# Reordering the denominator matmuls and the denominator-row update against the state update in the mLSTM head loop

A Trainium2 kernel in raw Bass, reviewed for correctness before it was run.

## The reference

~~~python
import jax, jax.numpy as jnp
from jax import lax
import numpy as np
D_MODEL = 1024
BATCH = 1
SEQ = 512
DEPTH = 1
DEC_BATCH = 8
DEC_SEQ = 4
PAST_LEN = 4096
PAGE_SIZE = 128
D_MIX = D_MODEL
D_CONV = D_MIX // 2
CONV_GROUPS = 8
CONV_W = 3
D_MLSTM = D_MIX - D_CONV
MLSTM_HEADS = 4
MLSTM_DH = D_MLSTM // MLSTM_HEADS
MLSTM_CHUNK = 64
D_IN = 3 * D_CONV + 4 * D_MLSTM + 2 * MLSTM_HEADS
PEER_HEADS = 8
PEER_NKEYS = 128
PEER_NEXP = PEER_NKEYS * PEER_NKEYS
PEER_DKEY = 256
PEER_DHALF = PEER_DKEY // 2
PEER_TOPK = 16
PEER_BLOCK = 256
EPS = 1e-6
kernel_name = "hybrid_conv_mlstm_peer_adaln_step"
def group_rmsnorm(x, n_groups, g):
    shp = x.shape
    xf = x.astype(jnp.float32).reshape(shp[:-1] + (n_groups, shp[-1] // n_groups))
    y = xf * lax.rsqrt(jnp.mean(xf * xf, axis=-1, keepdims=True) + EPS)
    return (y.reshape(shp) * g).astype(x.dtype)
def rmsnorm(x, g):
    return group_rmsnorm(x, 1, g)
def mlstm_chunk(carry, inp):
    C, n, m = carry
    q, k, v, li, lf = inp
    L = q.shape[2]
    b = jnp.cumsum(lf, axis=-1)
    a = b + m[..., None]
    causal = jnp.tril(jnp.ones((L, L), dtype=bool))
    dmat = jnp.where(causal, b[..., :, None] - b[..., None, :] + li[..., None, :], -jnp.inf)
    mt = jnp.maximum(a, jnp.max(dmat, axis=-1))
    w_inter = jnp.exp(a - mt)
    s = jnp.einsum('bhtd,bhsd->bhts', q, k) * jnp.exp(dmat - mt[..., None])
    num = w_inter[..., None] * jnp.einsum('bhtk,bhkv->bhtv', q, C) + jnp.einsum('bhts,bhsv->bhtv', s, v)
    den = w_inter * jnp.einsum('bhtk,bhk->bht', q, n) + jnp.sum(s, axis=-1)
    h = num / jnp.maximum(jnp.abs(den), jnp.exp(-mt))[..., None]
    bl = b[..., -1]
    gl = bl[..., None] - b + li
    m_new = jnp.maximum(bl + m, jnp.max(gl, axis=-1))
    w_old = jnp.exp(bl + m - m_new)
    w_s = jnp.exp(gl - m_new[..., None])
    C_new = w_old[..., None, None] * C + jnp.einsum('bhs,bhsk,bhsv->bhkv', w_s, k, v)
    n_new = w_old[..., None] * n + jnp.einsum('bhs,bhsk->bhk', w_s, k)
    return (C_new, n_new, m_new), h
def mlstm_sequence(q, k, v, li, lf, state):
    L = q.shape[2]
    chunk = MLSTM_CHUNK if (L % MLSTM_CHUNK == 0) else L
    if chunk == L:
        return mlstm_chunk(state, (q, k, v, li, lf))
    nc = L // chunk
    def to_chunks(t):
        t = t.reshape(t.shape[:2] + (nc, chunk) + t.shape[3:])
        return jnp.moveaxis(t, 2, 0)
    xs = (to_chunks(q), to_chunks(k), to_chunks(v), to_chunks(li), to_chunks(lf))
    new_state, hs = lax.scan(mlstm_chunk, state, xs)
    hs = jnp.moveaxis(hs, 0, 2)
    return new_state, hs.reshape(hs.shape[:2] + (L, hs.shape[-1]))
def token_mixer(h, conv_state, C0, n0, m0, w_in, w_conv, b_i, b_f, g_conv, g_mlstm, w_out):
    bsz, L, _ = h.shape
    z = h @ w_in
    sizes = [D_CONV] * 3 + [D_MLSTM] * 4 + [MLSTM_HEADS] * 2
    splits = [int(s) for s in np.cumsum(sizes)[:-1]]
    xc, bg, cg, q, k, v, o, ig, fg = jnp.split(z, splits, axis=-1)
    u = cg * xc
    full = jnp.concatenate([conv_state.astype(u.dtype), u], axis=1)
    conv = w_conv[0] * full[:, 0:L]
    for j in range(1, CONV_W):
        conv = conv + w_conv[j] * full[:, j:j + L]
    y_conv = bg * conv
    new_conv = full[:, L:]
    def heads(t):
        return t.reshape(bsz, L, MLSTM_HEADS, MLSTM_DH).transpose(0, 2, 1, 3).astype(jnp.float32)
    qh = heads(q)
    kh = heads(k) * (MLSTM_DH ** -0.5)
    vh = heads(v)
    li = (ig + b_i).astype(jnp.float32).transpose(0, 2, 1)
    lf = jax.nn.log_sigmoid((fg + b_f).astype(jnp.float32)).transpose(0, 2, 1)
    state = (C0.astype(jnp.float32), n0.astype(jnp.float32), m0.astype(jnp.float32))
    (Cn, nn_, mn), hm = mlstm_sequence(qh, kh, vh, li, lf, state)
    hm = hm.transpose(0, 2, 1, 3).reshape(bsz, L, D_MLSTM)
    hm = jax.nn.sigmoid(o.astype(jnp.float32)) * hm
    y_m = group_rmsnorm(hm, MLSTM_HEADS, g_mlstm).astype(h.dtype)
    y = jnp.concatenate([group_rmsnorm(y_conv, CONV_GROUPS, g_conv), y_m], axis=-1) @ w_out
    return y, new_conv, Cn, nn_, mn
def peer(h, w_pq, sub_keys, u_tab, v_tab):
    bsz, L, D = h.shape
    T = bsz * L
    nb = -(-T // PEER_BLOCK)
    xf = jnp.pad(h.reshape(T, D), ((0, nb * PEER_BLOCK - T), (0, 0))).reshape(nb, PEER_BLOCK, D)
    def block(xb):
        q = (xb @ w_pq).reshape(PEER_BLOCK, PEER_HEADS, 2, PEER_DHALF).astype(jnp.float32)
        s = jnp.einsum('thpd,phnd->thpn', q, sub_keys.astype(jnp.float32))
        s1, i1 = lax.top_k(s[:, :, 0], PEER_TOPK)
        s2, i2 = lax.top_k(s[:, :, 1], PEER_TOPK)
        cand = (s1[..., :, None] + s2[..., None, :]).reshape(PEER_BLOCK, PEER_HEADS, PEER_TOPK * PEER_TOPK)
        cidx = (i1[..., :, None] * PEER_NKEYS + i2[..., None, :]).reshape(PEER_BLOCK, PEER_HEADS, PEER_TOPK * PEER_TOPK)
        top, pos = lax.top_k(cand, PEER_TOPK)
        eidx = jnp.take_along_axis(cidx, pos, axis=-1)
        gate = jax.nn.softmax(top, axis=-1)
        a = jnp.einsum('thkd,td->thk', u_tab[eidx], xb).astype(jnp.float32)
        act = (jax.nn.gelu(a) * gate).astype(xb.dtype)
        return jnp.einsum('thk,thkd->td', act, v_tab[eidx])
    out = lax.map(block, xf).reshape(nb * PEER_BLOCK, D)[:T]
    return out.reshape(bsz, L, D)
def run_stack(x, c, st_conv, st_C, st_n, st_m, w_mod, b_mod, g_mix, w_in, w_conv, b_i, b_f,
              g_conv, g_mlstm, w_out, g_ffn, w_pq, sub_keys, u_tab, v_tab, g_final):
    convs, Cs, ns, ms = [], [], [], []
    for l in range(DEPTH):
        mod = jax.nn.silu(c) @ w_mod[l] + b_mod[l]
        sh1, sc1, gt1, sh2, sc2, gt2 = jnp.split(mod[:, None, :], 6, axis=-1)
        h = rmsnorm(x, g_mix[l]) * (1 + sc1) + sh1
        mix, cv, Cn, nn_, mn = token_mixer(h, st_conv[l], st_C[l], st_n[l], st_m[l], w_in[l], w_conv[l],
                                         b_i[l], b_f[l], g_conv[l], g_mlstm[l], w_out[l])
        x = x + gt1 * mix
        h = rmsnorm(x, g_ffn[l]) * (1 + sc2) + sh2
        x = x + gt2 * peer(h, w_pq[l], sub_keys[l], u_tab[l], v_tab[l])
        convs.append(cv); Cs.append(Cn); ns.append(nn_); ms.append(mn)
    return rmsnorm(x, g_final), jnp.stack(convs), jnp.stack(Cs), jnp.stack(ns), jnp.stack(ms)
def setup_inputs(seed: int = 0) -> dict:
    key = jax.random.key(seed)
    ks = jax.random.split(key, 32)
    nrm = jax.random.normal
    f32 = jnp.float32
    D = D_MODEL
    return {
        "x_prompt": nrm(ks[0], (BATCH, SEQ, D), f32),
        "x_sample": nrm(ks[1], (DEC_BATCH, DEC_SEQ, D), f32),
        "c_prompt": nrm(ks[2], (BATCH, D), f32),
        "c_sample": nrm(ks[3], (DEC_BATCH, D), f32),
        "state_conv": 0.5 * nrm(ks[4], (DEPTH, DEC_BATCH, CONV_W - 1, D_CONV), f32),
        "state_mlstm_C": 0.1 * nrm(ks[5], (DEPTH, DEC_BATCH, MLSTM_HEADS, MLSTM_DH, MLSTM_DH), f32),
        "state_mlstm_n": 0.1 * nrm(ks[6], (DEPTH, DEC_BATCH, MLSTM_HEADS, MLSTM_DH), f32),
        "state_mlstm_m": 0.5 * nrm(ks[7], (DEPTH, DEC_BATCH, MLSTM_HEADS), f32),
        "w_mod": 0.5 * D ** -0.5 * nrm(ks[8], (DEPTH, D, 6 * D), f32),
        "b_mod": 0.02 * nrm(ks[9], (DEPTH, 6 * D), f32),
        "g_mix": 1.0 + 0.02 * nrm(ks[10], (DEPTH, D), f32),
        "w_in": D ** -0.5 * nrm(ks[11], (DEPTH, D, D_IN), f32),
        "w_conv": CONV_W ** -0.5 * nrm(ks[12], (DEPTH, CONV_W, D_CONV), f32),
        "b_i": 0.1 * nrm(ks[13], (DEPTH, MLSTM_HEADS), f32),
        "b_f": jnp.linspace(3.0, 6.0, MLSTM_HEADS, dtype=f32)[None, :] + 0.1 * nrm(ks[14], (DEPTH, MLSTM_HEADS), f32),
        "g_conv": 1.0 + 0.02 * nrm(ks[15], (DEPTH, D_CONV), f32),
        "g_mlstm": 1.0 + 0.02 * nrm(ks[16], (DEPTH, D_MLSTM), f32),
        "w_out": D_MIX ** -0.5 * nrm(ks[17], (DEPTH, D_MIX, D), f32),
        "g_ffn": 1.0 + 0.02 * nrm(ks[18], (DEPTH, D), f32),
        "w_pq": D ** -0.5 * nrm(ks[19], (DEPTH, D, PEER_HEADS * PEER_DKEY), f32),
        "sub_keys": PEER_DHALF ** -0.5 * nrm(ks[20], (DEPTH, 2, PEER_HEADS, PEER_NKEYS, PEER_DHALF), f32),
        "u_tab": D ** -0.5 * nrm(ks[21], (DEPTH, PEER_NEXP, D), f32),
        "v_tab": nrm(ks[22], (DEPTH, PEER_NEXP, D), f32),
        "g_final": 1.0 + 0.02 * nrm(ks[23], (D,), f32),
    }
def reference(x_prompt, x_sample, c_prompt, c_sample, state_conv, state_mlstm_C, state_mlstm_n, state_mlstm_m,
              w_mod, b_mod, g_mix, w_in, w_conv, b_i, b_f, g_conv, g_mlstm, w_out, g_ffn, w_pq, sub_keys,
              u_tab, v_tab, g_final):
    weights = (w_mod, b_mod, g_mix, w_in, w_conv, b_i, b_f, g_conv, g_mlstm, w_out, g_ffn, w_pq, sub_keys,
               u_tab, v_tab, g_final)
    bp = x_prompt.shape[0]
    z_conv = jnp.zeros((DEPTH, bp, CONV_W - 1, D_CONV), x_prompt.dtype)
    z_C = jnp.zeros((DEPTH, bp, MLSTM_HEADS, MLSTM_DH, MLSTM_DH), jnp.float32)
    z_n = jnp.zeros((DEPTH, bp, MLSTM_HEADS, MLSTM_DH), jnp.float32)
    z_m = jnp.zeros((DEPTH, bp, MLSTM_HEADS), jnp.float32)
    y_prompt, conv_p, C_p, n_p, m_p = run_stack(x_prompt, c_prompt, z_conv, z_C, z_n, z_m, *weights)
    y_sample, conv_s, C_s, n_s, m_s = run_stack(x_sample, c_sample, state_conv, state_mlstm_C, state_mlstm_n,
                                                state_mlstm_m, *weights)
    return (y_prompt, y_sample, conv_p, C_p, n_p, m_p, conv_s, C_s, n_s, m_s)
_drawn_inputs = setup_inputs
def setup_inputs(seed=0):
    import zlib
    import numpy as np
    out = dict(_drawn_inputs(seed))
    spreads = {}
    factors = {'g_conv': 50.509, 'g_mlstm': 50.652, 'g_final': 25.113, 'g_ffn': 14.475}
    for name, (base, spread) in spreads.items():
        noise = np.random.default_rng([zlib.crc32(name.encode()), seed]).standard_normal(out[name].shape)
        drawn = base * np.exp(spread * noise) if base else spread * noise
        out[name] = __import__('jax').numpy.asarray(drawn.astype(out[name].dtype))
    for name, factor in factors.items():
        out[name] = (out[name] * factor).astype(out[name].dtype)
    return out
~~~

## The kernel before

This version passed the check below.

Parts that the change does not touch are left out, as marked.

~~~python
from contextlib import ExitStack
import concourse.bass as bass
from concourse import mybir
F32 = mybir.dt.float32
F32R = mybir.dt.float32r
U32 = mybir.dt.uint32
ALU = mybir.AluOpType
ACT = mybir.ActivationFunctionType
AXX = mybir.AxisListType.X
P = 128
D = 1024
KT = D // P
TP = 512
NB, NL = 8, 4
TS = NB * NL
T = TP + TS
HF = T // 2
NH = 4
DH = 128
DC = 512
CT = DC // P
NSEQ = 1 + NB
PH, PK = 8, 16
NKEY = 128
HP = 2 * PH
GC = 256
NMOD = 6 * D // GC
NIN = 1 + 7 * 512 // GC
NOUT = D // GC
NPQ = HP * NKEY // GC
NW = NMOD + NIN + NOUT + NPQ
NM1 = 2 * D // GC
RAW = 4
GR = 32 + NH
LOWEST = -3.0e38
BIG = 1.0e30
VEC = {}
# ... lines 38 to 42 left out
NVEC = _at
EOFF = [0, 512, 896, 1152]
EW = 1280
NCH = NKEY
GRP = 8
NT = 2 * NCH
STILES = [0, 128, 256, 384, T - P]
NST = len(STILES)
TB = 32
NTB = T // TB
STEP_TOK = TB // 4
Q_EXP = 12
Q_GATE = Q_EXP + 1
def build(nc, a, o):
    with ExitStack() as ctx:
        base, top = 17408, 229344
        ctx.enter_context(nc.sbuf_tensor("arena", [P, (top - 16512) // 4 - 8], F32))
        def at(name, shape, offset, dt=F32):
            n = 4
            for s in shape[1:]:
                n *= s
            assert base <= offset and offset + n <= top and offset % 32 == 0, (name, offset, n)
            return nc.alloc_sbuf_tensor_at(name, shape, dt, offset=offset)
        pos = [base]
# ... lines 67 to 88 left out
        rs = keep("rs", [P, T])
        fsel = keep("fsel", [P, CT + NH, GR])
        dsel = keep("dsel", [P, NH, GR])
        R0 = pos[0]
        RAW_AT = R0
        SPL_AT = RAW_AT + 32768
        H_AT = SPL_AT + 32768
        Z_AT = H_AT + 34816
        C_AT = Z_AT + 34816
        TAIL = C_AT + 17408 + 8224 + 768
# ... lines 99 to 125 left out
        bsel = at("bsel", [8, CT, P], TAIL + 6 * 2176 + 256)
        bselr = at("bselr", [GR, NH, P], TAIL + 6 * 2176 + 256 + 2048, F32R)
        mrow = at("mrow", [NSEQ, 2, GC], Z_AT)
        grp = at("grp", [GR, T], C_AT + 17408)
        drow = at("drow", [GR, T], C_AT + 17408 + 2176)
        erow = at("erow", [GR, T], C_AT + 17408 + 2 * 2176)
        grHi = at("grHi", [GR, T], C_AT + 17408 + 2 * 2176, F32R)
        grLo = at("grLo", [GR, T], C_AT + 17408 + 3 * 2176, F32R)
        mp = [H_AT]
        def mix(name, shape, dt=F32):
# ... lines 136 to 144 left out
        vw = mix("vw", [P, NH, DH + 1])
        er = mix("er", [P, EW + TS])
        vsw = mix("vsw", [TS, DH])
        vsm = mix("vsm", [TS, NB, DH])
# ... lines 149 to 155 left out
        qwi = mix("qwi", [P, NH, TS])
        qn = mix("qn", [P, NH, TS])
        wib = mix("wib", [P, NH, TS + NB])
        mb = at("mb", [P, NH, T], C_AT + 8704)
# ... lines 160 to 201 left out
        ga_dram = nc.dram_tensor("gelu_scratch", (NCH, P, T), F32, kind="Internal").ap()
        gt_dram = nc.dram_tensor("gate_scratch", (NCH // 4, P, NTB, 4 * TB), F32, kind="Internal").ap()
        ps = ctx.enter_context(nc.psum_tensor("ps", [P, 8, 512], F32))
# ... lines 205 to 212 left out
        def sem(name):
            return ctx.enter_context(nc.semaphore(name))
# ... lines 215 to 257 left out
        s_num = sem("numerator_done")
        s_den = sem("denominator_done")
        s_drow = sem("denominator_rows_ready")
        s_dsq = sem("denominator_term_ready")
# ... lines 262 to 326 left out
        def _(sp):
# ... lines 328 to 374 left out
            for n in range(NMOD + NIN + NOUT + 2, NW):
                load(n)
            def table(n, j, wait=True):
                if wait:
                    sp.wait_ge(s_tlo, n - RAW + 1)
                sp.dma_start(tab[:, j], a["tab"][bass.ds(n, 1)].rearrange("a p (k e) -> p (a k) e", k=KT)).then_inc(s_tab[j], 16)
            def gelu_back(c, j, wait=True):
                if wait:
                    sp.wait_ge(s_a32, c - 3)
                sp.dma_start(gin[:, j], ga_dram[bass.ds(c, 1)].rearrange("a p t -> p (a t)")).then_inc(s_gin[j], 16)
            def gates_back(q, slot, wait=True):
                if wait:
                    sp.wait_ge(s_a32, 4 * q - 4)
                sp.dma_start(gt[:, slot], gt_dram[bass.ds(q, 1)].rearrange("a p b (c t) -> p (a b) c t", c=4)).then_inc(s_gt[slot], 16)
            sp.wait_ge(s_out, 160)
            for j in range(RAW):
                table(j, j, wait=False)
            QD = Q_GATE + NTB
            with sp.Fori(1, QD) as i:
# ... lines 394 to 398 left out
            for s in s_gas:
                sp.wait_ge(s, 16 * (1 + 2 * QD - 2))
            gates_back(0, 0, wait=False)
            gelu_back(0, 0, wait=False)
            gelu_back(1, 1, wait=False)
            table(4 * QD + 5, 1)
            gates_back(1, 1, wait=False)
            gelu_back(2, 2, wait=False)
            gelu_back(3, 3, wait=False)
            table(4 * QD + 6, 2)
            gelu_back(4, 0)
# ... lines 410 to 436 left out
        def _(pool):
# ... lines 438 to 441 left out
            pool.memset(bmask[:], 1.0)
            pool.iota(iota[:], [[1, P]], base=0, channel_multiplier=0, allow_small_or_imprecise_dtypes=True)
            pool.memset(bsel[:], 1.0)
            link(pool.memset(sel[:], 0.0))
# ... lines 446 to 490 left out
        def _(pe):
            mm = nc.tensor.matmul
            def square_sum(r):
                pe.wait_ge(s_ssq, KT * (r + 1))
                for h in range(2):
                    last = mm(ps[:, 4 + h, 0:HF], ones[:], rs[:, h * HF:(h + 1) * HF], start=True, stop=True)
                last.then_inc(s_nrm, 1)
            def project(g0, ng, made=None, one=False):
                def granule(g, slot, units, n, first_wait, fresh=False):
                    pe.wait_ge(s_whi, g + 1)
                    pe.wait_ge(s_wlo, g + 1)
                    for u in range(units):
# ... lines 503 to 505 left out
                        for k in range(KT):
                            if fresh and u == 0:
                                pe.wait_ge(s_hlo, made + k + 1)
                            hi = wHi[:, slot, k, u * P:(u + 1) * P]
                            lo = wLo[:, slot, k, u * P:(u + 1) * P]
                            for w, x, first, end in ((lo, hHi, k == 0, False), (hi, hHi, False, False),
                                                     (hi, hLo, False, k == KT - 1)):
                                for h in range(2):
                                    last = mm(ps[:, s + h, 0:HF], w, x[:, k, h * HF:(h + 1) * HF],
                                              start=first, stop=end)
                        last.then_inc(s_pj, 1)
                    pe.wait_ge(s_pj, n + units)
                    pe.sem_inc(s_wfree, 1)
                if one:
                    granule(g0, 0, 1, 0, False, True)
                else:
                    if made is not None:
                        granule(g0, g0 % 2, 2, 2 * g0 - 1, True, True)
                        granule(g0 + 1, (g0 + 1) % 2, 2, 2 * g0 + 1, True)
                        g0, ng = g0 + 2, ng - 2
                    with pe.Fori(0, ng // 2) as i:
                        for q in range(2):
                            granule(2 * i + (g0 + q), (g0 + q) % 2, 2, 4 * i + (2 * (g0 + q) - 1), True)
            pe.sem_inc(s_gmm, 2)
            pe.sem_inc(s_modt, 2)
            pe.wait_ge(s_const, 2)
            pe.wait_ge(s_silu, 1)
            def mod_rows(n, j, landed):
                pe.wait_ge(s_raw[j], 16 * landed)
                pe.wait_ge(s_modr, n + 1)
                for k in range(KT):
                    last = mm(ps[0:NSEQ, j % 2, 0:GC], cT[:, k, :], raw[:, j, k, :], start=(k == 0), stop=(k == KT - 1))
                last.then_inc(s_modp, 1)
            def mod_columns(n, j, bank=7, n0=NM1):
                pe.wait_ge(s_modr, n + 3)
                for u in range(2):
                    last = mm(ps[:, bank, bass.ds(2 * NSEQ * (n - n0) + NSEQ * u, NSEQ)], mrow[:, j % 2, u * P:(u + 1) * P],
                              ident[0:NSEQ, 0:NSEQ], start=True, stop=True)
                last.then_inc(s_modt, 1)
            for n in range(NM1):
# ... lines 546 to 554 left out
                    p = NM1 + 2 + j
                    mod_rows(RAW * i + (NM1 + j), p % RAW, i + (p // RAW + 1))
                    mod_columns(RAW * i + (NM1 + j - 1), (j - 1) % RAW)
            for n in range(NMOD - RAW + 1, NMOD + 1):
                if n < NMOD:
                    mod_rows(n, (n + 2) % RAW, (n + 2) // RAW + 1)
                mod_columns(n - 1, (n - 1) % RAW)
            project(0, 1, 0, one=True)
            project(1, NIN - 1)
            pe.wait_ge(s_rows, 1)
            pe.wait_ge(s_rowx, 1)
            for h in range(NH):
                if h >= 2:
                    pe.wait_ge(s_bce, h - 1)
                for i in range(2):
                    last = mm(ps[:, 4 + 2 * (h % 2) + i, 0:HF], sel[:, h, :], row_m[:, i * HF:(i + 1) * HF],
                              start=True, stop=True)
                last.then_inc(s_bc, 1)
            pe.wait_ge(s_ev, 2 * NIN - 1 + 1)
            for h in range(NH):
                last = mm(ps[:, 3, 40 * h:40 * h + TS + NB], sel[:, h, :], small[:, 10:50], start=True, stop=True)
            last.then_inc(s_bc, 1)
            for w, src in enumerate((row_r, row_li)):
                for i in range(NH + 1):
                    n = P if i < NH else TS
                    c = (w * (NH + 1) + i) * NH
                    last = nc.tensor.transpose(ps[0:n, 0, c:c + NH], src[0:NH, i * P:i * P + n], ident[0:NH, 0:NH])
            last.then_inc(s_col, 1)
            def group_sum(n, conv, head, banks):
                pe.wait_ge(s_gsq, n + 1)
                parts = [(i, slot) for i, slot in ((conv, 0), (None if head is None else CT + head, 1)) if i is not None]
                for i, slot in parts:
                    for q in range(2):
                        last = mm(ps[0:GR, banks[q], 0:HF], fsel[:, i, :], sq[:, slot, q * HF:(q + 1) * HF],
                                  start=(i == parts[0][0]), stop=(i == parts[-1][0]))
                last.then_inc(s_gst, 1)
            for h in range(NH):
                if h == 0:
                    pe.wait_ge(s_colc, 1)
                else:
                    pe.wait_ge(s_stb, h)
                for i in range(NH):
                    nc.tensor.transpose(ps[:, 0, i * P:(i + 1) * P], zk[:, h, i * P:(i + 1) * P], ident[:])
                    nc.tensor.transpose(ps[:, 1, i * P:(i + 1) * P], zv[:, h, i * P:(i + 1) * P], ident[:])
                nc.tensor.transpose(ps[0:TS, 2, 0:P], zk[:, h, TP:T], ident[:])
                nc.tensor.transpose(ps[0:TS, 2, P:2 * P], zv[:, h, TP:T], ident[:]).then_inc(s_tok, 1)
                if h == 0:
                    pe.wait_ge(s_bce, NH + 1)
                else:
                    pe.wait_ge(s_stc, h)
                for i, (b, c) in enumerate(((3, 0), (4, 0), (5, 0), (4, 384))):
                    mm(ps[:, b, c:c + TP - i * P], zk[:, h, i * P:(i + 1) * P], zq[:, h, i * P:TP], start=True, stop=True)
                mm(ps[0:TS, 5, 256:256 + TS], zk[:, h, TP:T], zq[:, h, TP:T], start=True, stop=True).then_inc(s_sp, 1)
                pe.wait_ge(s_tokc, h + 1)
                group_sum(h, h, h - 1 if h else None, (0, 1))
                pe.wait_ge(s_p, h + 1)
                for i in range(NH):
                    mm(ps[:, 6, i * P:TP], vtok[:, i, :], er[:, EOFF[i]:EOFF[i] + TP - i * P],
                       start=(i == 0), stop=(i == NH - 1))
                pe.wait_ge(s_c0, 16 * (h + 1))
                pe.wait_ge(s_qn, 1)
                for b in range(NB):
                    mm(ps[:, 2, 256 + b * NL:256 + (b + 1) * NL], csb[:, b, :], qwi[:, h, b * NL:(b + 1) * NL],
                       start=(b == 0), stop=False)
                mm(ps[:, 2, 256:256 + TS], vtok[0:TS, NH, :], er[0:TS, EW:EW + TS], start=False, stop=True).then_inc(s_num, 1)
                for i in range(NH):
                    mm(ps[0:GR, 7, i * P:TP], dsel[:, h, :], er[:, EOFF[i]:EOFF[i] + TP - i * P],
                       start=(h == 0 and i == 0), stop=(h == NH - 1 and i == NH - 1))
                mm(ps[0:GR, 5, 288:288 + TS], dsel[:, h, :], qn[:, h, :], start=True, stop=False)
                mm(ps[0:GR, 5, 288:288 + TS], dsel[0:TS, h, :], er[0:TS, EW:EW + TS], start=False, stop=True).then_inc(s_den, 1)
                pe.wait_ge(s_vw, h + 1)
                pe.wait_ge(s_gacc, h + 1)
                for i in range(NH):
                    mm(ps[:, 0, 0:DH + 1], ktok[:, i, :], vw[:, i, :], start=(i == 0), stop=(i == NH - 1))
                mm(ps[:, 0, 136:136 + NB], ktok[0:TS, NH, :], wsm[:], start=True, stop=True)
                for i, b in enumerate((1, 3)):
                    last = mm(ps[:, b, :], ktok[0:TS, NH, :], vsm[:, 4 * i:4 * i + 4, :], start=True, stop=True)
                last.then_inc(s_stp, 1)
            pe.wait_ge(s_stc, NH)
            group_sum(NH, None, NH - 1, (4, 5))
            pe.wait_ge(s_glo, 1)
            for i in range(CT + NH):
                if i >= 4:
                    pe.wait_ge(s_y, i - 1)
                rows = slice(0, 8) if i < CT else slice(32, GR)
                for x in (grHi, grLo):
                    for h in range(2):
                        last = mm(bcast_pair(i)[:, h], bselr[rows, i % 4, :], x[rows, h * HF:(h + 1) * HF],
                                  start=(x is grHi), stop=(x is grLo))
                last.then_inc(s_gbc, 1)
            project(NIN, NOUT, KT)
            square_sum(1)
            project(NIN + NOUT, NPQ, 2 * KT)
            pe.wait_ge(s_key, 16)
            pe.wait_ge(s_ev, 1 + 2 * (NIN + NOUT + NPQ) - 1)
            for i, t0 in enumerate(STILES):
                if i >= 2:
                    pe.wait_ge(s_sc, i - 1)
                for j in range(HP):
                    last = mm(ps[:, 4 * ((i + 1) % 2) + j // 4, (j % 4) * NKEY:(j % 4 + 1) * NKEY], qT[:, j, t0:t0 + P],
                              keys[:, j, :], start=True, stop=True)
                last.then_inc(s_scp, 1)
            pe.wait_ge(s_sc, NST - 1)
            def product(n, j, hi_in, lo_in, free):
                pe.wait_ge(s_tlo, n + 1)
                pe.wait_ge(*free)
                s = 2 * (j % 2)
                for k in range(KT):
                    hi, lo = tHi[:, j % 2, k, :], tLo[:, j % 2, k, :]
                    for w, x, first, end in ((lo, hi_in, k == 0, False), (hi, hi_in, False, False),
                                             (hi, lo_in, False, k == KT - 1)):
                        for h in range(2):
                            last = mm(ps[:, s + h, 0:HF], w, x[:, k, h * HF:(h + 1) * HF], start=first, stop=end)
                last.then_inc(s_prod, 1)
            def gate_product(st, j):
                pe.wait_ge(s_oh, st + 2)
                pe.wait_ge(s_gadd, st + 1)
                for t in range(STEP_TOK):
                    last = mm(ps[:, 4 + t // 2, (t % 2) * 2 * P:(t % 2 + 1) * 2 * P], oh2[:, j % 2, t, :],
                              w1[:, j % 2, t].rearrange("p w c -> p (w c)"), start=True, stop=True)
                last.then_inc(s_gmm, 1)
            with pe.Fori(0, Q_GATE) as i:
                for j in range(4):
                    product(4 * i + j, j, hHi, hLo, (s_gelu, 4 * i + (j + 1)))
            pe.wait_ge(s_best, 1)
            for q in range(3):
                for i in range(NST):
                    out = ps[:, 4 + q, i * P:(i + 1) * P] if i < 4 else ps[:, 7, q * P:(q + 1) * P]
                    last = nc.tensor.transpose(out, best[:, q, i, :], ident[:])
            last.then_inc(s_bestT, 1)
            with pe.Fori(0, NTB) as i:
                for j in range(4):
                    product(4 * i + (4 * Q_GATE + j), j, hHi, hLo, (s_gelu, 4 * i + (4 * Q_GATE + j + 1)))
                    gate_product(4 * i + j, j)
            for n in range(4 * (Q_GATE + NTB), NCH):
                product(n, n % 4, hHi, hLo, (s_gelu, n + 1))
            pe.wait_ge(s_gelu, NCH + 1)
            with pe.Fori(0, NCH // GRP // 2 - 1) as i:
                for g in range(2):
                    pe.wait_ge(s_alo, 2 * GRP * i + GRP * (g + 1))
                    for j in range(KT):
                        n = 2 * GRP * i + (GRP * g + j)
                        product(n + NCH, j, actHi[g], actLo[g], (s_flush, n + (KT - 1)))
            for g in range(2):
# ... lines 699 to 704 left out
        def _(act):
# ... lines 706 to 740 left out
            for n in range(NM1 + 1):
# ... lines 742 to 747 left out
                if n == NM1 - 3:
                    act.wait_ge(s_const, 2)
                    rms(0)
                if n >= NM1 - 2 and n < NM1:
                    hi_part(n - NM1 + 2)
            h_hi_samples(0)
# ... lines 754 to 799 left out
            for h in range(NH):
# ... lines 801 to 814 left out
                act.wait_ge(s_er, h + 1)
                f(er[:, 0:EW], er[:, 0:EW], ACT.Exp, scale=-1.0)
                f(er[0:TS, EW:EW + TS], er[0:TS, EW:EW + TS], ACT.Exp, scale=-1.0).then_inc(s_ex, 1)
                if h < 2:
                    hi_part(NIN + h)
# ... lines 820 to 822 left out
            act.wait_ge(s_drow, 1)
            f(drow[32:GR], drow[32:GR], ACT.Square, scale=1e-3).then_inc(s_dsq, 1)
            act.wait_ge(s_gsum, 1)
            f(grp[:], grp[:], ACT.Sqrt).then_inc(s_grms, 1)
# ... lines 827 to 890 left out
            for i in range(Q_GATE + NTB, NCH // 4):
                for j in range(4):
# ... lines 893 to 895 left out
                    a_step(i, j)
            def out_step(i, s, prep=True, split=True):
                if prep:
                    act_hi(16 * i + (s + GRP), (s // GRP + 1) % 2, s % GRP)
# ... lines 900 to 914 left out
        def _(v):
            link = linker(v, s_dch)
            tt, tsc, stt = nc.vector.tensor_tensor, nc.vector.tensor_scalar, nc.vector.scalar_tensor_tensor
            def add_square(r, k):
# ... lines 919 to 921 left out
                else:
                    v.wait_ge(s_ssq, KT * r + k)
                    tt(rs[:], rs[:], sq[:, k % 2], ALU.add).then_inc(s_ssq, 1)
            def sample_mod(r, func, m):
                hs = smp(hf[:, :, TP:T])
# ... lines 927 to 929 left out
            def lo_tile(r, k):
                v.wait_ge(s_hhi, (2 * KT if r else 0) + k + 1)
                stt(hLo[:, k, 0:TP], hf[:, k, 0:TP], mod[:, 3 * r * KT + k, 0:1], hHi[:, k, 0:TP].bitcast(F32),
                    ALU.add, ALU.subtract).then_inc(s_hlo, 1)
            def make_h(r):
                v.wait_ge(s_rms, r + 1)
                link(nc.vector.reciprocal(rs[:], rs[:]))
                link(tt(hf[:, :, TP:T], xT[:, :, TP:T], rs[:, TP:T].unsqueeze(1).broadcast_to([P, KT, TS]), ALU.mult))
                if r == 0:
                    v.wait_ge(s_modt, NM1 + 2)
                    mod_part(0, 2 * KT, 6)
                    link(stt(amod[:, 0], mod[:, KT:2 * KT], 1.0, over(span("g_mix"), NSEQ), ALU.add, ALU.mult))
                link(sample_mod(r, ALU.mult, amod[:, r, :, 1:NSEQ]))
                sample_mod(r, ALU.add, mod[:, 3 * r * KT:(3 * r + 1) * KT, 1:NSEQ]).then_inc(s_smp, 1)
                norm_tile(r, 0)
                norm_tile(r, 1)
# ... lines 946 to 951 left out
            def mod_part(k0, k1, bank):
                link(tt(mod[:, k0:k1], ps[:, bank, 0:(k1 - k0) * NSEQ].rearrange("p (k s) -> p k s", s=NSEQ),
                        over(vec[:, VEC["b_mod"][0] + k0:VEC["b_mod"][0] + k1], NSEQ), ALU.add))
            nc.vector.memset(eps[:], 1e-6)
            nc.vector.memset(dsel[:], 0.0)
            link(nc.vector.memset(fsel[:], 0.0))
            for i in range(CT):
                for q in range(2):
                    nc.vector.memset(fsel[64 * q:64 * q + 64, i, 2 * i + q:2 * i + q + 1], 1.0 / 64)
            for h in range(NH):
                nc.vector.memset(fsel[:, CT + h, 32 + h:33 + h], 1.0 / DH)
                nc.vector.memset(dsel[:, h, 32 + h:33 + h], 1.0)
            nc.vector.memset(ones[:], 1.0).then_inc(s_const, 1)
            v.wait_ge(s_x, 16)
# ... lines 966 to 970 left out
            mod_part(2 * KT, 6 * KT, 7)
            link(stt(amod[:, 1], mod[:, 4 * KT:5 * KT], 1.0, over(span("g_ffn"), NSEQ), ALU.add, ALU.mult))
            link(nc.vector.memset(row_z, 1.0))
            nc.vector.memset(row_z[:, TP:T].rearrange("p (b l) -> p b l", l=NL)[:, :, 0:1], 0.0)
            v.wait_ge(s_ev, 1 + 1)
            link(nc.vector.tensor_copy(row_lf[:], row_li[32:32 + NH, :]))
            tsc(row_li[0:NH], row_li[0:NH], gbias[:, 0:1], None, ALU.add)
            link(tsc(row_lf[:], row_lf[:], gbias[:, 1:2], None, ALU.add))
            stt(row_t[:], row_lf[:], -1.0, row_lf[:], ALU.mult, ALU.min).then_inc(s_rowa, 1)
            v.wait_ge(s_rowe, 1)
            link(stt(row_lf[:], row_lf[:], 0.0, row_t[:], ALU.min, ALU.subtract))
            link(nc.vector.tensor_tensor_scan(row_b[:], row_z, row_lf[:], 0.0, ALU.mult, ALU.add))
            tsc(row_z, row_z, 1.0, BIG, ALU.subtract, ALU.mult)
            link(tt(row_r[:], row_li[0:NH], row_b[:], ALU.subtract))
# ... lines 985 to 987 left out
            link(tt(first, first, m0, ALU.max))
            link(nc.vector.tensor_tensor_scan(row_m[:], row_z, row_t[:], 0.0, ALU.add, ALU.max))
            ms = row_m[:, TP:T].rearrange("p (b l) -> p b l", l=NL)
            ml = ms[:, :, NL - 1]
            rsm = row_r[:, TP:T].rearrange("p (b l) -> p b l", l=NL)
            link(tt(row_t[:], row_b[:], row_m[:], ALU.add))
            nc.vector.tensor_copy(mout[:, 0:1], row_t[:, TP - 1:TP])
            nc.vector.tensor_copy(mout[:, 1:NSEQ], row_t[:, TP:T].rearrange("p (b l) -> p b l", l=NL)[:, :, NL - 1])
            tsc(row_li[0:NH, 0:TP], row_r[:, 0:TP], row_m[:, TP - 1:TP], None, ALU.subtract)
            tt(row_li[0:NH, TP:T].rearrange("p (b l) -> p b l", l=NL), rsm, over(ml, NL), ALU.subtract)
            tt(wold, m0, ml, ALU.subtract)
            tt(wi.rearrange("p (b l) -> p b l", l=NL), over(m0, NL), ms, ALU.subtract).then_inc(s_rows, 1)
            v.wait_ge(s_ev, 13 + 1)
            v.wait_ge(s_state, 16)
            nc.vector.memset(up[:, :, 0:2], 0.0)
            tt(up[:, :, 2:2 + TP], up[:, :, 2:2 + TP], xc[:, :, 0:TP], ALU.mult)
            link(tt(us[:, :, :, 2:2 + NL], us[:, :, :, 2:2 + NL], smp(xc[:, :, TP:T]), ALU.mult))
            v.sem_inc(s_convout, 1)
            for j in range(3):
                for i in range(CT):
                    w = col("w_conv", j * CT + i)
                    yp, ys = xc[:, i, 0:TP], xc[:, i, TP:T].rearrange("p (b l) -> p b l", l=NL)
                    if j == 0:
                        tsc(yp, up[:, i, j:j + TP], w, None, ALU.mult)
                        last = tsc(ys, us[:, i, :, j:j + NL], w, None, ALU.mult)
                    else:
                        stt(yp, up[:, i, j:j + TP], w, yp, ALU.mult, ALU.add)
                        last = stt(ys, us[:, i, :, j:j + NL], w, ys, ALU.mult, ALU.add)
                link(last)
            tt(xc[:], xc[:], bg[:], ALU.mult).then_inc(s_conv, 1)
            gv = grp[:].rearrange("p (h t) -> p h t", h=2)
            v.wait_ge(s_bce, NH + 1)
            v.wait_ge(s_out, 32)
            nc.vector.memset(drow[:], 0.0)
            nc.vector.tensor_copy(erow[32:GR], row_t[:])
            nc.vector.tensor_copy(bselr[32:GR], sel[:])
            nc.vector.tensor_copy(bselr[0:8], bsel[:])
            link(nc.vector.memset(grp[:], 1e-6))
            link(nc.vector.memset(grp[32:GR], 0.0))
            v.wait_ge(s_n0, 16)
            v.wait_ge(s_colc, 1)
            link(tt(qwi[:], zq[:, :, TP:T], wib[:, :, 0:TS], ALU.mult))
            tt(smp(qn[:]), smp(qwi[:]), over(n0[:], NL), ALU.mult).then_inc(s_qn, 1)
            for h in range(NH):
                if h:
                    v.wait_ge(s_den, h)
                for i in range(NH):
                    tsc(er[:, EOFF[i]:EOFF[i] + TP - i * P], mb[:, h, i * P:TP], rcol[:, 0, i, h:h + 1], 0.0,
                        ALU.subtract, ALU.max)
                tsc(er[0:TS, EW:EW + TS], mb[0:TS, h, TP:T], rcol[0:TS, 0, NH, h:h + 1], 0.0,
                    ALU.subtract, ALU.max).then_inc(s_er, 1)
                v.wait_ge(s_tokc, h + 1)
                if h:
                    v.wait_ge(s_stp, h)
                tt(vw[:, :, 0:DH], vtok[:, 0:NH, :], over(rcol[:, 1, 0:NH, h], DH), ALU.mult)
                nc.vector.tensor_copy(vw[:, :, DH], rcol[:, 1, 0:NH, h])
                tsc(wsm[:], bmask[:], rcol[0:TS, 1, NH, h:h + 1], None, ALU.mult)
                link(tsc(vsw[:], vtok[0:TS, NH, :], rcol[0:TS, 1, NH, h:h + 1], None, ALU.mult))
                tt(vsm[:], vsw[:].unsqueeze(1).broadcast_to([TS, NB, DH]), over(bmask[:], DH), ALU.mult).then_inc(s_vw, 1)
                v.wait_ge(s_ex, h + 1)
                v.wait_ge(s_sp, h + 1)
                for i in range(NH):
                    c = EOFF[i]
                    last = tt(er[:, c:c + P], er[:, c:c + P], cmask[:], ALU.mult)
                link(tt(er[0:TS, EW:EW + TS], er[0:TS, EW:EW + TS], smask[:], ALU.mult))
                for i, (b, c) in enumerate(((3, 0), (4, 0), (5, 0), (4, 384))):
                    e = er[:, EOFF[i]:EOFF[i] + TP - i * P]
                    tt(e, e, ps[:, b, c:c + TP - i * P], ALU.mult)
                tt(er[0:TS, EW:EW + TS], er[0:TS, EW:EW + TS], ps[0:TS, 5, 256:256 + TS], ALU.mult).then_inc(s_p, 1)
                v.wait_ge(s_gst, h + 1)
                link(tt(gv, gv, ps[0:GR, 0:2, 0:HF], ALU.add))
                v.sem_inc(s_gacc, 1)
                v.wait_ge(s_num, h + 1)
                tt(zq[:, h, 0:TP], ps[:, 6, :], zo[:, h, 0:TP], ALU.mult)
                tt(zq[:, h, TP:T], ps[:, 2, 256:256 + TS], zo[:, h, TP:T], ALU.mult).then_inc(s_hm, 1)
                v.wait_ge(s_den, h + 1)
                tt(drow[32:GR, TP:T], drow[32:GR, TP:T], ps[32:GR, 5, 288:288 + TS], ALU.add)
                tt(nso[:, h], n0[:, h], wib[:, h, TS:TS + NB], ALU.mult)
                link(tt(csb[:], csb[:], over(wib[:, h, TS:TS + NB], DH), ALU.mult))
                v.wait_ge(s_stp, h + 1)
                tt(csb[:, 0:4], csb[:, 0:4], ps[:, 1, :].rearrange("p (b d) -> p b d", b=4), ALU.add)
                nc.vector.tensor_copy(cst[:, h], ps[:, 0, 0:DH])
                nc.vector.tensor_copy(npo[:, h:h + 1], ps[:, 0, DH:DH + 1])
                tt(nso[:, h], nso[:, h], ps[:, 0, 136:136 + NB], ALU.add).then_inc(s_stb, 1)
                tt(csb[:, 4:8], csb[:, 4:8], ps[:, 3, :].rearrange("p (b d) -> p b d", b=4), ALU.add).then_inc(s_stc, 1)
            dp, dsm = drow[32:GR, 0:TP], drow[32:GR, TP:T]
            tt(dp, erow[32:GR, 0:TP], ps[32:GR, 7, :], ALU.max)
            link(stt(dsm, dsm, -1.0, dsm, ALU.mult, ALU.max))
            tt(dsm, erow[32:GR, TP:T], dsm, ALU.max)
            stt(dp, ps[32:GR, 7, :], -1.0, dp, ALU.mult, ALU.max).then_inc(s_drow, 1)
            v.wait_ge(s_gst, NH + 1)
            link(tt(gv, gv, ps[0:GR, 4:6, 0:HF], ALU.add))
            v.wait_ge(s_dsq, 1)
            tt(grp[32:GR], grp[32:GR], drow[32:GR], ALU.add).then_inc(s_gsum, 1)
            v.wait_ge(s_grms, 1)
            nc.vector.reciprocal(grp[:], grp[:]).then_inc(s_grow, 1)
            v.wait_ge(s_ghi, 1)
            tt(grLo[:], grp[:], grHi[:].bitcast(F32), ALU.subtract).then_inc(s_glo, 1)
            def mixer_lo(k):
                v.wait_ge(s_hhi, KT + k + 1)
                tt(hLo[:, k], (xc if k < CT else zq)[:, k % 4], hHi[:, k].bitcast(F32), ALU.subtract).then_inc(s_hlo, 1)
            for i in range(CT + NH):
                v.wait_ge(s_gbc, i + 1)
                y = (xc if i < CT else zq)[:, i % 4].rearrange("p (h t) -> p h t", h=2)
                stt(y, y, col("g_conv", i) if i < CT else col("g_mlstm", i - CT), bcast_pair(i),
                    ALU.mult, ALU.mult).then_inc(s_y, 1)
                if i:
                    mixer_lo(i - 1)
            mixer_lo(KT - 1)
            for k in range(KT):
                v.wait_ge(s_ev, 1 + 2 * NIN - 1 + k + 1)
                xs = xT[:, k, TP:T].rearrange("p (b l) -> p b l", l=NL)
                ms_ = hf[:, k, TP:T].rearrange("p (b l) -> p b l", l=NL)
                stt(xT[:, k, 0:TP], hf[:, k, 0:TP], mod[:, 2 * KT + k, 0:1], xT[:, k, 0:TP], ALU.mult, ALU.add)
                link(tt(ms_, ms_, over(mod[:, 2 * KT + k, 1:NSEQ], NL), ALU.mult))
                tt(xs, xs, ms_, ALU.add).then_inc(s_x1, 1)
                if k:
                    add_square(1, k - 1)
            add_square(1, KT - 1)
            v.wait_ge(s_x1, KT)
            make_h(1)
            CHAIN = 15
            def chain(i, n):
                v.wait_ge(s_tk, CHAIN * i + n)
                v.nop(nofuse=True)
            v.wait_ge(s_scp, NST)
            with v.Fori(0, NST) as i:
                def row(j):
                    return scur[:, j]
                v.wait_ge(s_sc, i + 1)
                nc.vector.tensor_copy(scur[:], sc[:, bass.ds(i, 1)].rearrange("p a j n -> p (a j) n")).then_inc(s_tk, 1)
                chain(i, 1)
                for j in range(HP):
                    last = nc.vector.max(m16[:, j, 0:8], row(j))
                last.then_inc(s_tk, 1)
                chain(i, 2)
                for j in range(HP):
                    nc.vector.max_index(ix[:, j, 0:8], m16[:, j, 0:8], row(j))
                    last = nc.vector.match_replace(row(j), m16[:, j, 0:8], row(j), LOWEST)
                last.then_inc(s_tk, 1)
                chain(i, 3)
                for j in range(HP):
                    last = nc.vector.max(m16[:, j, 8:16], row(j))
                last.then_inc(s_tk, 1)
                chain(i, 4)
                for j in range(HP):
                    last = nc.vector.max_index(ix[:, j, 8:16], m16[:, j, 8:16], row(j))
                last.then_inc(s_tk, 1)
                halves = m16[:].rearrange("p (h two) k -> p h two k", two=2)
                chain(i, 5)
                nc.vector.tensor_copy(ixf[:], ix[:])
                tt(cand[:], over(halves[:, :, 0, :], PK),
                   halves[:, :, 1, :].unsqueeze(2).broadcast_to([P, PH, PK, PK]), ALU.add).then_inc(s_tk, 1)
                chain(i, 6)
                def sums(h):
# ... lines 1143 to 1181 left out
                for w in range(2):
                    last = nc.vector.tensor_reduce(best[:, 1 + w, bass.ds(i, 1), :].rearrange("p a n -> p (a n)"),
                                                   e[w][:].rearrange("p h k a -> p (h k) a"), AXX, ALU.add)
                last.then_inc(s_tk, 1)
                v.wait_ge(s_tk, CHAIN * i + 15)
            v.sem_inc(s_top, 1)
            v.wait_ge(s_gexp, 1)
            w_ = best[:, 0].rearrange("p i (h k) -> p (i h) k", k=PK)
            link(nc.vector.tensor_reduce(ssum[:], w_, AXX, ALU.add))
            link(nc.vector.reciprocal(ssum[:], ssum[:]))
            tt(w_, w_, over(ssum[:], PK), ALU.mult).then_inc(s_best, 1)
# ... lines 1193 to 1212 left out
            def add_lo(i, j):
                v.wait_ge(s_gev, 4 * i + (j + 1))
                g_ = stage[:, bass.ds(i % 2, 1), :, STEP_TOK * j:STEP_TOK * (j + 1)].rearrange("p s c t -> p t (s c)")
                tt(g_, g_, ps[:, 4:8, :].rearrange("p b (t w c) -> p (b t) w c", w=2, c=P)[:, :, 1, :], ALU.add).then_inc(s_gadd, 1)
            v.sem_inc(s_gadd, 1)
            v.sem_inc(s_oh, 1)
# ... lines 1219 to 1232 left out
            for c in range(GRP):
# ... lines 1234 to 1237 left out
                act_lo(0, c, c + 1)
            def out_step(i, s, prep=True):
                if prep:
                    c = s + GRP
# ... lines 1242 to 1249 left out
                v.wait_ge(s_flush, 16 * i + (s + 1))
                tt(av, av, pair(s), ALU.add).then_inc(s_flush, 1)
            v.wait_ge(s_gelu, NCH + 2)
            v.sem_inc(s_flush, 1)
# ... lines 1254 to 1256 left out
            for s in range(16):
                out_step(NCH // 16 - 1, s, prep=s < 8)
                if s >= 8:
# ... lines 1260 to 1262 left out
                    v.wait_ge(s_flush, NCH - 8 + k + 1 + KT)
                    stt(xT[:, k, 0:TP], acc[:, k, 0:TP], mod[:, 5 * KT + k, 0:1], xT[:, k, 0:TP], ALU.mult, ALU.add)
                    link(tt(ms_, ms_, over(mod[:, 5 * KT + k, 1:NSEQ], NL), ALU.mult))
                    tt(xs, xs, ms_, ALU.add).then_inc(s_x1, 1)
                    if k:
                        add_square(2, k - 1)
# ... lines 1269 to 1273 left out
def kernel(**inputs):
# ... lines 1275 to 1302 left out
    outs = {"y": (P, KT, T), "conv_p": (P, CT, 2), "conv_s": (P, CT, NB, 2), "C_p": (P, NH, DH), "n_p": (P, NH),
            "C_s": (P, NH, NB, DH), "n_s": (P, NH, NB), "m": (NH, NSEQ)}
    nc = bacc.Bacc("TRN2", target_bir_lowering=False, num_devices=1)
    arrays = {k: np.ascontiguousarray(v) for k, v in arrays.items()}
    a = {k: nc.dram_tensor("in_" + k, v.shape, mybir.dt.from_np(v.dtype), kind="ExternalInput").ap() for k, v in arrays.items()}
    o = {k: nc.dram_tensor("out_" + k, s, F32, kind="ExternalOutput").ap() for k, s in outs.items()}
# ... lines 1309 to 1320 left out
~~~

## The change

In each head, the tensor engine now issues the state-update matmuls and signals `s_stp` before it runs the denominator matmuls into banks 7 and 5. The Vector engine can therefore start its `csb`, `cst`, `npo` and `nso` work without waiting for the denominators. It waits for `s_den` and adds the sample denominators into `drow` only after it has released banks 0 and 1 with `s_stb`. The arithmetic is unchanged; only the overlap between the two engines moves.

~~~diff
--- before.py
+++ after.py
@@ -616,21 +616,21 @@
                 for b in range(NB):
                     mm(ps[:, 2, 256 + b * NL:256 + (b + 1) * NL], csb[:, b, :], qwi[:, h, b * NL:(b + 1) * NL],
                        start=(b == 0), stop=False)
                 mm(ps[:, 2, 256:256 + TS], vtok[0:TS, NH, :], er[0:TS, EW:EW + TS], start=False, stop=True).then_inc(s_num, 1)
-                for i in range(NH):
-                    mm(ps[0:GR, 7, i * P:TP], dsel[:, h, :], er[:, EOFF[i]:EOFF[i] + TP - i * P],
-                       start=(h == 0 and i == 0), stop=(h == NH - 1 and i == NH - 1))
-                mm(ps[0:GR, 5, 288:288 + TS], dsel[:, h, :], qn[:, h, :], start=True, stop=False)
-                mm(ps[0:GR, 5, 288:288 + TS], dsel[0:TS, h, :], er[0:TS, EW:EW + TS], start=False, stop=True).then_inc(s_den, 1)
                 pe.wait_ge(s_vw, h + 1)
                 pe.wait_ge(s_gacc, h + 1)
                 for i in range(NH):
                     mm(ps[:, 0, 0:DH + 1], ktok[:, i, :], vw[:, i, :], start=(i == 0), stop=(i == NH - 1))
                 mm(ps[:, 0, 136:136 + NB], ktok[0:TS, NH, :], wsm[:], start=True, stop=True)
                 for i, b in enumerate((1, 3)):
                     last = mm(ps[:, b, :], ktok[0:TS, NH, :], vsm[:, 4 * i:4 * i + 4, :], start=True, stop=True)
                 last.then_inc(s_stp, 1)
+                for i in range(NH):
+                    mm(ps[0:GR, 7, i * P:TP], dsel[:, h, :], er[:, EOFF[i]:EOFF[i] + TP - i * P],
+                       start=(h == 0 and i == 0), stop=(h == NH - 1 and i == NH - 1))
+                mm(ps[0:GR, 5, 288:288 + TS], dsel[:, h, :], qn[:, h, :], start=True, stop=False)
+                mm(ps[0:GR, 5, 288:288 + TS], dsel[0:TS, h, :], er[0:TS, EW:EW + TS], start=False, stop=True).then_inc(s_den, 1)
             pe.wait_ge(s_stc, NH)
             group_sum(NH, None, NH - 1, (4, 5))
             pe.wait_ge(s_glo, 1)
             for i in range(CT + NH):
@@ -1059,17 +1059,17 @@
                 v.sem_inc(s_gacc, 1)
                 v.wait_ge(s_num, h + 1)
                 tt(zq[:, h, 0:TP], ps[:, 6, :], zo[:, h, 0:TP], ALU.mult)
                 tt(zq[:, h, TP:T], ps[:, 2, 256:256 + TS], zo[:, h, TP:T], ALU.mult).then_inc(s_hm, 1)
-                v.wait_ge(s_den, h + 1)
-                tt(drow[32:GR, TP:T], drow[32:GR, TP:T], ps[32:GR, 5, 288:288 + TS], ALU.add)
                 tt(nso[:, h], n0[:, h], wib[:, h, TS:TS + NB], ALU.mult)
                 link(tt(csb[:], csb[:], over(wib[:, h, TS:TS + NB], DH), ALU.mult))
                 v.wait_ge(s_stp, h + 1)
                 tt(csb[:, 0:4], csb[:, 0:4], ps[:, 1, :].rearrange("p (b d) -> p b d", b=4), ALU.add)
                 nc.vector.tensor_copy(cst[:, h], ps[:, 0, 0:DH])
                 nc.vector.tensor_copy(npo[:, h:h + 1], ps[:, 0, DH:DH + 1])
                 tt(nso[:, h], nso[:, h], ps[:, 0, 136:136 + NB], ALU.add).then_inc(s_stb, 1)
+                v.wait_ge(s_den, h + 1)
+                tt(drow[32:GR, TP:T], drow[32:GR, TP:T], ps[32:GR, 5, 288:288 + TS], ALU.add)
                 tt(csb[:, 4:8], csb[:, 4:8], ps[:, 3, :].rearrange("p (b d) -> p b d", b=4), ALU.add).then_inc(s_stc, 1)
             dp, dsm = drow[32:GR, 0:TP], drow[32:GR, TP:T]
             tt(dp, erow[32:GR, 0:TP], ps[32:GR, 7, :], ALU.max)
             link(stt(dsm, dsm, -1.0, dsm, ALU.mult, ALU.max))
~~~

## The check

The check is the build for the chip, then a run in the instruction-level simulator with its race detector on. The run must end, and the outputs must be finite and agree with the reference within bounds. The ways it can end:

A. it passes
B. a data race: two accesses to the same memory (SBUF, PSUM or DRAM) that nothing orders, a PSUM bank conflict among them
C. a semaphore race: a wait that different increments can meet, or an increment or clear that is not ordered with a wait and can change what the wait sees
D. deadlock or hang: instructions wait on each other for ever, whether the build finds the cycle, the simulator stops, or the run times out
E. NaN or inf turns up in an output or on the way
F. wrong values: finite, but they differ from the reference by more than the check allows
G. a read of memory that was never written or still holds another tile's data, or an access out of bounds
H. the build refuses the kernel: no space, an operand or instruction that the hardware rules do not allow, or a check of the builder such as low-precision accumulation
I. the chip stops the program with an error

## The review, before the run

**Deadlock and counts.** PE raises `s_stp` and then `s_den` with no wait between them. DVE waits `s_stp >= h + 1` and then `s_den >= h + 1`. Each semaphore still gets one increment per head, four in all. The PE waits before the state matmuls (`s_vw`, `s_gacc`) are met by earlier DVE work. The next head's `s_stb` and `s_stc` waits need only `s_den`, which PE has already issued. No cycle.

**PSUM bank 5, columns 288:320.** PE writes them after `s_p`, so DVE has finished its score reads. DVE reads them after `s_den`. The next writes to bank 5 follow `pe.wait_ge(s_stc, h)`, and the `drow` add precedes the `csb[:, 4:8]` add that raises `s_stc`. After the loop, `group_sum(NH, None, NH - 1, (4, 5))` is behind `s_stc >= NH`. Safe.

**PSUM bank 7.** It accumulates over four heads with one start flag. DVE first reads it after `s_den >= 4`. Safe.

**Banks 0, 1, 3.** While PE writes banks 7 and 5, DVE reads banks 1 and 0. The bank 0/1 reads end before `s_stb`, the bank 3 read before `s_stc`. No overlap.

**`er`.** The delayed matmuls still read it. DVE overwrites it only after `v.wait_ge(s_den, h)` at the top of the next head. Safe.

**`csb`.** DVE now scales it without first waiting for `s_den`. Its PE readers come before the matmul that raises `s_num`, and DVE waits for `s_num`. Safe.

**`vw`, `vsm`, `wsm`.** Still guarded by `s_stp`. `qn` and `dsel` do not change in the loop.

**`nso`.** The multiply and the later add still have `link(tt(csb[:], ...))` between them. Safe.

**`drow[32:GR, TP:T]`.** This deserves the least trust. DVE both writes and reads it. DVE program order does not make a result visible to a later DVE instruction; the Trainium skill's VectorE page says a same-engine read-after-write needs a semaphore.

The kernel follows that rule throughout. `link` wraps producers, `add_square` waits on the `s_ssq` that DVE itself raises, and `out_step` waits on its own `s_flush` although the same tile recurs only every eighth step.

Before the change, the `drow` add was followed by `link(tt(csb[:], ...))` in the same head. Waiting for that later instruction also covered the add.

Now the add comes after that link. For heads 0 to 2 the next head contains several links, such as `link(tsc(vsw[:], ...))`, before `drow` is touched again. For head 3 the DVE stream is:

1. `tt(drow[32:GR, TP:T], ..., ps[32:GR, 5, 288:288 + TS], ALU.add)`, with no increment
2. `tt(csb[:, 4:8], ...).then_inc(s_stc, 1)`
3. `tt(dp, erow[32:GR, 0:TP], ps[32:GR, 7, :], ALU.max)`
4. `link(stt(dsm, dsm, -1.0, dsm, ALU.mult, ALU.max))`, where `dsm` is `drow[32:GR, TP:T]`

Instruction 4 reads and overwrites the 32 columns on 4 partitions that instruction 1 wrote. DVE waits on nothing between them. PE waits on `s_stc`; DVE does not. The wait inside the `link` of instruction 4 comes after its own read. The last DVE wait, `s_den >= 4`, precedes instruction 1. The pair is unordered by any semaphore.

On silicon the two intervening operations probably hide this: the same page reports that one intervening DVE operation removed the stale read. A race detector that works from semaphores does not credit that distance. The values themselves should come out right.

**Numerics, shapes, uninitialised reads.** The operands and the accumulation order within each bank are unchanged. `drow` is still zeroed and linked before the loop. No new allocation or operand form appears.

The main doubt is whether the detector accepts a same-engine dependence two instructions apart. The self-waits in the base version suggest it does not.

Chances: A 11%, B 83%, C 2%, D 1%, E 0.5%, F 1%, G 0.5%, H 0.5%, I 0.5%.

Forecast: B.

## The result

The version failed with a data race.

~~~text
RaceCondition: Single-core race (core 0)
READ(drow_92) without proper synchronization with prior op WRITE(drow_92) which is DVE instruction #233, but this READ is only synchronized with DVE instructions through #228.
Prior Instruction I-6548 : DVE TensorTensor wait:S[denominator_done]>=4 out=[dt.float32@drow_92_set+17920:[[544, 4], [1, 32]]] in=[dt.float32@drow_92_set+17920:[[544, 4], [1, 32]], dt.float32@ps_set+133920:[[4096, 4], [1, 32]]] op=AluOpType.add 
Current Instruction I-6551 : DVE TensorScalarPtr out=[dt.float32@drow_92_set+17920:[[544, 4], [1, 32]]] in=[dt.float32@drow_92_set+17920:[[544, 4], [1, 32]], -1, dt.float32@drow_92_set+17920:[[544, 4], [1, 32]]] op0=AluOpType.mult reverse0=False op1=AluOpType.max reverse1=False apply_transpose=False is_tensor_scalar_addr=False is_scalar_tensor_tensor=True is_tensor_tensor_scan=False negate_second_output=False  update:S[vector_chain]++1
~~~

## The repair

A later version passed the same check. Against the failing version:

~~~diff
--- before.py
+++ after.py
@@ -1065,18 +1065,19 @@
                 v.wait_ge(s_stp, h + 1)
                 tt(csb[:, 0:4], csb[:, 0:4], ps[:, 1, :].rearrange("p (b d) -> p b d", b=4), ALU.add)
                 nc.vector.tensor_copy(cst[:, h], ps[:, 0, 0:DH])
                 nc.vector.tensor_copy(npo[:, h:h + 1], ps[:, 0, DH:DH + 1])
                 tt(nso[:, h], nso[:, h], ps[:, 0, 136:136 + NB], ALU.add).then_inc(s_stb, 1)
                 v.wait_ge(s_den, h + 1)
                 tt(drow[32:GR, TP:T], drow[32:GR, TP:T], ps[32:GR, 5, 288:288 + TS], ALU.add)
                 tt(csb[:, 4:8], csb[:, 4:8], ps[:, 3, :].rearrange("p (b d) -> p b d", b=4), ALU.add).then_inc(s_stc, 1)
             dp, dsm = drow[32:GR, 0:TP], drow[32:GR, TP:T]
+            v.wait_ge(s_stc, NH)
             tt(dp, erow[32:GR, 0:TP], ps[32:GR, 7, :], ALU.max)
             link(stt(dsm, dsm, -1.0, dsm, ALU.mult, ALU.max))
             tt(dsm, erow[32:GR, TP:T], dsm, ALU.max)
             stt(dp, ps[32:GR, 7, :], -1.0, dp, ALU.mult, ALU.max).then_inc(s_drow, 1)
             v.wait_ge(s_gst, NH + 1)
             link(tt(gv, gv, ps[0:GR, 4:6, 0:HF], ALU.add))
             v.wait_ge(s_dsq, 1)
             tt(grp[32:GR], grp[32:GR], drow[32:GR], ALU.add).then_inc(s_gsum, 1)
             v.wait_ge(s_grms, 1)
~~~

## Why

The fault is an unordered read-after-write on `drow[32:GR, TP:T]`, with the Vector engine on both sides.

The change moved `tt(drow[32:GR, TP:T], drow[32:GR, TP:T], ps[32:GR, 5, 288:288 + TS], ALU.add)` from above `link(tt(csb[:], csb[:], over(wib[:, h, TS:TS + NB], DH), ALU.mult))` to below the `nso` add. The line carries no increment of its own in either place. Above the link, it was covered by the wait on that later instruction. Below it, nothing covers it before the read of `dsm` that follows the last head.

The tool's write has `wait:S[denominator_done]>=4`. Only the trip `h = 3` of `v.wait_ge(s_den, h + 1)` waits for 4, so this is the add of the last head. From there the Vector engine issues:

1. the `drow` add, I-6548
2. the `csb[:, 4:8]` add, which raises `s_stc`
3. `tt(dp, erow[32:GR, 0:TP], ps[32:GR, 7, :], ALU.max)`
4. `link(stt(dsm, dsm, -1.0, dsm, ALU.mult, ALU.max))`, I-6551

Counting three instructions on from I-6548 gives I-6551. The tool prints both with the same region, 4 partitions by 32 columns. That is `dsm = drow[32:GR, TP:T]`, with `GR = 36` and `TS = 32`. I-6551 increments `vector_chain` but waits on nothing.

The instruction numbers fit too. The write is #233. Counting back through the `nso` add, the `npo` copy, the `cst` copy and the `csb[:, 0:4]` add gives #232 to #229, so #228 is the linked scaling of `csb`. The message says the read is ordered only through #228. Before the change the `drow` add came ahead of that link, so the link's wait reached past it. The body of `linker` is left out above, so its increment-and-wait behaviour is inferred from its use and from the printed `vector_chain` update.

The other waits do not help. `v.wait_ge(s_den, h + 1)` orders the Vector engine after PE and stands before the write. PE waits for `s_stc`, but that does not hold the Vector engine. In trips 0 to 2, the next head's links, such as the one on `vsw`, stand before the next `drow` add.

The repair adds one line, `v.wait_ge(s_stc, NH)`, before the `dp` instruction. `s_stc` is raised once per head by the `csb[:, 4:8]` add, which directly follows the `drow` add. The count of 4 is therefore reached only when the last head's `csb[:, 4:8]` add has completed. The Vector engine works its queue in order, and the detector accepts a wait on a later instruction as covering the earlier one, as it did for the old `csb` link.

This is a cure, because the reader now waits for a completion that follows the write. The wait cannot hang: all four increments come from earlier instructions of the same stream, and PE has already issued what they need. All other lines in the repair's diff are context, and the new matmul order stays.

Wrapping the `drow` add itself in `link` should also order the pair, at the price of a wait in every head (not run).

## On a chip

Harm is possible but not likely. The Trainium skill's page "VectorE: DVE Perf Modes" reports stale same-engine reads without a semaphore, and reports that one intervening Vector instruction removed them; here two stand between, but that is a measurement and not a guarantee. By the code, a stale read could lose the last head's sample denominators, since `dsel` puts head 3 in row 35; no chip run is shown.

## The review in hindsight

The review forecast B and named the exact pair. The step that decided it was asking what had ordered the `drow` add before the move. It found that "Waiting for that later instruction also covered the add", and then listed the last head's stream up to the read of `dsm` without finding a wait. Checking heads 0 to 2 separately placed the fault at the loop's exit, where the tool reports it.

The doubt it left open was whether the detector credits a distance of two instructions on one engine. It answered that from the waits the base version places on its own increments, and the run confirmed it. There is no real flaw in the argument; one slip without effect is the remark that the next head's `s_stb` wait needs `s_den`, since `s_stb` is raised ahead of the `s_den` wait in its head and needs `s_stp`.

## What to carry to other kernels

When an instruction without its own increment is moved, look for the later instruction whose wait used to cover it, and check that such a wait still stands between it and every later reader on the same engine. Check the code after a loop separately, because the next trip's waits do not exist after the last trip. A wait by another engine on the semaphore does not by itself order the engine that raised it.
